# A change to a kernel

A Trainium2 kernel in raw Bass. Each change is traced through the code before it is run; then its result is given, and at the end why.

## The inputs

From the reference program:

~~~python
D_MODEL = 1024
BATCH = 1
SEQ = 512
DEPTH = 2
CTX_LEN = 256
GRID_W = 64
HEAD_DIM = 64
N_HEADS_A = 8
N_KV_A = 2
N_HEADS_B = 8
N_KV_B = 2
WINDOW = 128
BLOCK = 128
D_FF = -(-8 * D_MODEL // (3 * 256)) * 256
ROPE_THETA = 10000.0
NORM_EPS = 1e-6
NEG_INF = -1e30
Q_A = N_HEADS_A * HEAD_DIM
KV_A = N_KV_A * HEAD_DIM
Q_B = N_HEADS_B * HEAD_DIM
KV_B = N_KV_B * HEAD_DIM
IN_SIZES = (Q_A, KV_A, KV_A, Q_B, KV_B, KV_B, D_MODEL, D_MODEL)
IN_COLS = Q_A + 2 * KV_A + Q_B + 2 * KV_B + 2 * D_MODEL
ROPE_BASE = 10000.0
RW_HEADS = 4
RW_HEAD_DIM = 64
RW_DIM = RW_HEADS * RW_HEAD_DIM
RW_DECAY_RANK = 32
RW_A_RANK = 32
RW_V_RANK = 32
RW_GATE_RANK = 64
RW_GN_EPS = 64e-5
RW_IN = 3 * RW_DIM + RW_DECAY_RANK + RW_A_RANK + RW_GATE_RANK
RET_HEADS = 4
RET_HEAD_DIM = 64
RET_DIM = RET_HEADS * RET_HEAD_DIM
RET_CHUNK = 128
RET_IN = 4 * RET_DIM
MLA_HEADS = 8
MLA_NOPE = 64
MLA_ROPE = 32
MLA_V = 64
MLA_Q_RANK = 384
MLA_KV_RANK = 256
MLA_DIM = MLA_HEADS * MLA_V
ATTN_BLOCK = 128
def setup_inputs(seed=0):
    out = dict(first_inputs(seed))
    for name, value in second_inputs(seed + 1).items():
        if name != "x":
            out[name + "_2"] = value
    return out
def setup_inputs(seed=0):
    import zlib
    import numpy as np
    out = dict(_drawn_inputs(seed))
    spreads = {}
    factors = {'b_ada': 2.802,
     'norm1_g': 8.0,
     'norm2_g': 4.044,
     'q_norm_g': 8.0,
     'k_norm_g': 8.0,
     'sink_a': 8.0,
     'rw_w2_2': 3.706,
     'rw_a0_2': 3.879,
     'rw_k_k_2': 3.875,
     'rw_gn_w_2': 2.873,
     'rw_gn_b_2': 8.0,
     'rw_v0_2': 200.0,
     'mla_q_norm_2': 7.486,
     'mla_kv_norm_2': 4.463,
     'rw_v1_2': 8.0,
     'rw_v2_2': 8.0}
    for name, (base, spread) in spreads.items():
        noise = np.random.default_rng([zlib.crc32(name.encode()), seed]).standard_normal(out[name].shape)
        drawn = base * np.exp(spread * noise) if base else spread * noise
        out[name] = jnp.asarray(drawn.astype(out[name].dtype))
    for name, factor in factors.items():
        out[name] = (out[name] * factor).astype(out[name].dtype)
    return out
~~~

## The kernel

This version passes the check below. Parts that the changes do not touch are left out, as marked.

~~~python
from contextlib import ExitStack
import numpy as np
# ... lines 3 to 8 stand in the diff
AX_X = mybir.AxisListType.X
P = 128
D = 1024
KD = D // P
S = 512
C = 256
T = S + C
DEPTH = 2
HD = 64
HEADS = 8
GRID_W = 64
BLOCK = 128
DFF = 2816
KF = DFF // P
EPS = 1e-6
# ... lines 24 to 30 stand in the diff
RET_DIM, RET_HEADS = 256, 4
RW_HEADS = 4
RET_SCALE = HD ** -0.5
CHUNK = 64
Q_RANK, KV_RANK, NOPE, ROPE = 384, 256, 64, 32
Z2_R, Z2_K, Z2_V, Z2_L, Z2_RQ, Z2_RK, Z2_RV, Z2_RG, Z2_QL, Z2_KVL, Z2_KR = 0, 2, 4, 6, 7, 9, 11, 13, 15, 18, 20
Z2_TILES = 21
THETA = 10000.0
def col_units(w):
    k, n = w.shape
    kt = k // P
# ... lines 42 to 48 left out
    at = 0
# ... lines 50 to 55 left out
def weight_stream(a):
    out = []
    order = head_order()
    for l in range(DEPTH):
# ... lines 60 to 64 left out
        gate, up = col_units(a["w_ffn_gate"][l]), col_units(a["w_ffn_up"][l])
        out.append(np.stack([gate, up], axis=1).reshape(-1, P, UNIT))
        out.append(col_units(a["w_ffn_down"][l]))
    for l in range(DEPTH):
# ... lines 69 to 81 left out
        for part in range(2):
# ... lines 83 to 85 left out
        gate, up = col_units(a["w_gate_up_2"][l][:, :DFF]), col_units(a["w_gate_up_2"][l][:, DFF:])
        out.append(np.stack([gate, up], axis=1).reshape(-1, P, UNIT))
# ... lines 88 to 91 left out
def small_params(a):
    twice = lambda v: np.concatenate([v, v])[:, None]
    rows = lambda v: np.broadcast_to(v[None, :], (P, v.shape[0]))
    parts = {"final1": columns(a["final_norm_g"]), "final2": columns(a["final_norm_2"])}
# ... lines 96 to 121 left out
    before = i[:, None] < i[None, :]
# ... lines 123 to 138 left out
    before = i[:, None] < i[None, :]
# ... lines 140 to 160 left out
def pack(parts):
    at, where, rows = 0, {}, []
    for name, m in parts.items():
        where[name] = (at, m.shape[1])
        at += m.shape[1]
        rows.append(np.asarray(m, np.float32))
    return np.ascontiguousarray(np.concatenate(rows, axis=1)), where
class Count:
    def __init__(self, sem):
        self.sem, self.base = sem, 0
    def at(self, n):
        return self.base + n
class Chain:
    def __init__(self, sem):
        self.sem, self.base, self.step, self.loop = sem, 0, 0, None
    def link(self, engine, ins):
# ... lines 177 to 179 left out
        engine.wait_ge(self.sem, value if self.loop is None else self.loop + value)
    def enter(self, i, per):
        self.base, self.step = self.base + self.step, 0
        self.loop, self.per = i * per, per
    def leave(self, times):
        assert self.step == self.per, (self.step, self.per)
        self.base, self.step, self.loop = self.base + times * self.per, 0, None
# ... lines 187 to 193 stand in the diff
            if chain:
                chain.enter(i, g.body * links)
            for c in range(g.body):
                emit(i * g.body + c, c, i)
        if chain:
            chain.leave(g.turns)
    for t in range(g.turns * g.body, g.tiles):
# ... lines 201 to 230 stand in the diff
        values_in = count("values_in")
        left_v = count("left_psum_v")
        left_s = count("left_psum_s")
        act_ready = count("act_ready")
# ... lines 235 to 240 left out
        chain_v, chain_s, chain_g = chain("chain_v"), chain("chain_s"), chain("chain_g")
        z = arena[:, :].rearrange("p (n t) -> p n t", t=T)
        hidL = arena[:, 0:KF * S].rearrange("p (n t) -> p n t", t=S)
        hidC = arena[:, KF * S:KF * T].rearrange("p (n t) -> p n t", t=C)
        def col(name, n=0, w=1):
            at, _ = where[name]
            return small[:, at + n:at + n + w]
        def con(name):
            at, n = where1[name]
# ... lines 250 to 256 stand in the diff
            def load(u, c, i):
# ... lines 258 to 264 stand in the diff
            if turns:
                with sync.Fori(0, turns) as i:
                    for c in range(RING):
                        load(sync.snap(i * RING + (first + c)), c, i)
            for c in range(turns * RING, n):
                load(first + c, c, None)
            stream["sent"] = max(first, upto)
# ... lines 272 to 281 stand in the diff
                if i is not None or left_s.base:
                    pe.wait_ge(left_s.sem, t + (left_s.base - 1) if g.on_scalar else left_s.base)
# ... lines 284 to 311 stand in the diff
                sync.dma_start(small[:, :], dram["small"]).then_inc(params_in.sem, 16)
                sync.dma_start(const[:, :], dram["const1"]).then_inc(params_in.sem, 16)
                sync.dma_start(csil[:, :, :], dram["cond"]).then_inc(params_in.sem, 16)
                sync.dma_start(xL[:, :, :], dram["x"]).then_inc(params_in.sem, 16)
                sync.dma_start(xC[:, :, :], dram["ctx"]).then_inc(params_in.sem, 16)
# ... lines 317 to 319 left out
            def _(dve):
                dve.memset(eps[:, 0:1], EPS).then_inc(left_v.sem, 1)
                dve.memset(eps[:, 1:2], 64e-5).then_inc(left_v.sem, 1)
            @block.scalar
            def _(act):
                act.wait_ge(params_in.sem, 80)
                act.activation(csil[:, :, :], csil[:, :, :], ACT.Silu).then_inc(left_s.sem, 1)
# ... lines 327 to 333 stand in the diff
                    load_units(sync, stream["used"] + g.tiles + RING)
                @block.tensor
                def _(pe):
                    u0 = stream["used"]
                    def emit(t, c, i):
                        wait_unit(pe, u0 + c, 1, i)
# ... lines 340 to 350 stand in the diff
                    chain_v.link(dve, ins)
                    for n, name in enumerate(("g1", "g2")):
                        for s in range(2):
                            at = 24 * n + KD
# ... lines 355 to 357 left out
            stream["used"] += g.tiles
# ... lines 359 to 363 left out
        def norm(segs, gain_of, shift_of=None):
            n_seg, total = len(segs), sum(s[1] for s in segs)
            with nc.Block() as block:
                @block.scalar
                def _(act):
# ... lines 369 to 374 left out
                    act.wait_ge(pe_ready.sem, pe_ready.at(KD))
# ... lines 376 to 392 left out
                def _(dve):
                    dve.wait_ge(act_ready.sem, act_ready.at(KD + 1))
# ... lines 395 to 400 left out
            act_ready.base += KD + 1
            pe_ready.base += KD
            vec_ready.base += KD
# ... lines 404 to 413 stand in the diff
                    for g in gemms:
                        gemm_tensor(pe, g)
                        finish_gemm(g)
# ... lines 417 to 432 stand in the diff
                wait_tile(dve, g, t)
                dve.tensor_copy(g.zL[:, bass.ds(t + g.z0, 1), 0:S].rearrange("p a t -> p (a t)"),
                                bank(4 * (c % 2))).then_inc(left_v.sem, 1)
            def scalar(self, act, g, t, c):
                if g.on_scalar:
                    wait_tile(act, g, t)
                    act.activation(z[:, bass.ds(t + g.z0, 1), S:T].rearrange("p a t -> p (a t)"),
                                   bank(4 * (c % 2) + 1, C), ACT.Copy).then_inc(left_s.sem, 1)
# ... lines 441 to 447 stand in the diff
        def heads_norm_rope(l):
            both = l == 0
            copies = [(v, n) for v in range(2) for n in range(T // P)]
            normed = [(Z_KB, "kg", 0, T)] + [(Z_QB + j, "qg", 0, T if both else S) for j in range(4)]
            turned = [Z_KA] + [Z_QA + j for j in range(4)] + [Z_KB] + [Z_QB + j for j in range(4)]
            with nc.Block() as block:
# ... lines 454 to 479 left out
                def _(act):
                    def square(m):
# ... lines 482 to 484 left out
                        act.activation(work[:, m % 2, a:b], z[:, tile, a:b], ACT.Square).then_inc(act_ready.sem, 1)
                    for m, (v, n) in enumerate(copies):
                        act.wait_ge(values_in.sem, values_in.at(m + 1))
                        act.activation(vtok[:, n, v * P:v * P + P], bank(4 + m % 2, P),
                                       ACT.Copy).then_inc(left_s.sem, 1)
                    square(0)
                    square(1)
                    for m, (tile, g, a, b) in enumerate(normed):
# ... lines 493 to 496 left out
                        act.activation(rstd[:, m % 2, a:b], ps[:, at:at + b - a], ACT.Sqrt,
                                       bias=eps[:, 0:1]).then_inc(act_second.sem, 1)
# ... lines 499 to 501 left out
                def _(dve):
# ... lines 503 to 508 left out
                    for m, tile in enumerate(turned):
# ... lines 510 to 512 left out
                        dve.tensor_tensor(tmp[:, m % 2, 0:S], bank(4 + m % 2), con("sin1"), ALU.mult).then_inc(left_v.sem, 1)
                @block.gpsimd
                def _(pool):
                    for m, tile in enumerate(turned):
# ... lines 517 to 519 left out
                        pool.tensor_tensor(z[:, tile, 0:S], z[:, tile, 0:S], tmp[:, m % 2, 0:S],
                                           ALU.add).then_inc(pool_ready.sem, 1)
# ... lines 522 to 532 left out
        def attention(tasks, scale):
            n = len(tasks)
            T_AT, O_AT = 2048, 2048 + 896
            with nc.Block() as block:
# ... lines 537 to 567 left out
                def _(dve):
                    for i in range(n + 3):
# ... lines 570 to 574 left out
                        if i < n:
                            t, b, st = tasks[i], (i % 2) * 1024, stat[:, i % 4, :]
                            dve.wait_ge(scores_in.sem, scores_in.at(i + 1))
                            for at, mask in t["masks"]:
                                part = ps[:, b + at:b + at + P]
# ... lines 580 to 598 left out
                def _(act):
                    for i in range(n + 1):
# ... lines 601 to 610 left out
                        if 0 <= i - 1 < n:
# ... lines 612 to 616 left out
                            act.activation(tmp[:, j % 2, 0:t["keys"]], ps[:, b:b + t["keys"]], ACT.Copy).then_inc(turned_out.sem, 1)
# ... lines 618 to 642 left out
                                      "values": [v_of(0, m) for m in ctx_tiles + near], "base": base,
# ... lines 644 to 653 left out
                                          "values": [v_of(branch, m) for m in ctx_tiles],
                                          "y": hC[row, 4 * branch + pair, n * P:n * P + P]})
            return tasks
        class Merge:
            links, beside = 1, True
            def scalar(self, act, g, t, c):
                width = S + C * (len(g.segs) - 1)
                for z0 in (Z_GA, Z_GB):
                    gate = z[:, bass.ds(t + z0, 1), 0:width].rearrange("p a t -> p (a t)")
                    ins = act.activation(gate, gate, ACT.Sigmoid)
                ins.then_inc(act_ready.sem, 1)
            def vector(self, dve, g, t, c):
                wait_tile(dve, g, t)
# ... lines 667 to 673 stand in the diff
                chain_v.link(dve, ins)
                width = S + C * (len(g.segs) - 1)
                gate = z[:, bass.ds(t + Z_GA, 1), 0:width].rearrange("p a t -> p (a t)")
                dve.tensor_tensor(gate, gate, tmp[:, 0, 0:width], ALU.add).then_inc(left_v.sem, 1)
        class Residual:
            links, scalar = 0, None
            def __init__(self, gate):
# ... lines 681 to 687 stand in the diff
                ins.then_inc(left_v.sem, 1)
        class Swiglu:
            links, beside = 0, False
# ... lines 691 to 713 stand in the diff
            norm(segs1(True), lambda k, s: gain[:, 0, k, s:s + 1], lambda k, s: mod[:, k, s:s + 1])
# ... lines 715 to 730 stand in the diff
        v_first = hC[:, 0:4, :].rearrange("p (a b) t -> p a (b t)", a=2)
        def con2(name):
            at, n = where2[name]
            return arena[:, CONST2 + at:CONST2 + at + n]
# ... lines 735 to 739 left out
        def trig_tables():
# ... lines 741 to 747 left out
            turns, red = tmp[:, 1, 0:S], rstd[:, 1, 0:S]
            with nc.Block() as block:
                @block.sync
                def _(sync):
                    sync.dma_start(arena[:, CONST2:], dram["const2"]).then_inc(params_in.sem, 16)
# ... lines 753 to 783 left out
        def rwkv_prepare(l):
# ... lines 785 to 788 left out
            u0 = stream["used"]
            slot = u0 % RING
            slot2 = (u0 + 1) % RING
            with nc.Block() as block:
# ... lines 793 to 796 left out
                def _(pe):
                    wait_unit(pe, u0)
                    pe.wait_ge(low_in.sem, low_in.at(1))
                    for n in range(6):
                        mm = pe.matmul(bank(n), ring[:, slot, n * P:n * P + P], z2[:, Z2_L, :], start=True, stop=True)
                    if l > 0:
                        pe.wait_ge(shifted.sem, shifted.at(3))
# ... lines 804 to 810 stand in the diff
                        pe.wait_ge(low_out.sem, low_out.at(1))
# ... lines 812 to 818 stand in the diff
                        mm = pe.matmul(bank(2 + n), con("sum_head"), t0[:, n, :], start=True, stop=True)
                    mm.then_inc(kk_sum.sem, 1)
# ... lines 821 to 825 left out
                def _(act):
                    act.wait_ge(shifted.sem, shifted.at(1))
# ... lines 828 to 834 stand in the diff
                    if l > 0:
                        act.activation(rstd[0:RW_V, 0, 0:S], ps[0:RW_V, 6 * BANK:7 * BANK], ACT.Copy).then_inc(v_in.sem, 1)
                    for n in range(2):
                        ins = act.activation(W_A[:, n, :], bank(2 + n), ACT.Sigmoid, bias=col(f"a0{l}", n))
                    ins.then_inc(low_out.sem, 1)
                    for n in range(2):
# ... lines 841 to 847 stand in the diff
                        ins.then_inc(v_out.sem, 1)
                    act.wait_ge(kk_root.sem, kk_root.at(1))
                    act.activation(t0, W_KK, ACT.Square).then_inc(kk_sq.sem, 1)
                    act.wait_ge(kk_root.sem, kk_root.at(2))
                    act.activation(rstd[:, :, 0:S], rstd[:, :, 0:S], ACT.Sqrt).then_inc(kk_sq.sem, 1)
# ... lines 853 to 856 left out
                def _(dve):
                    link = lambda ins: chain_v.link(dve, ins)
                    for m, tile in enumerate(order):
# ... lines 860 to 862 left out
                        dve.scalar_tensor_tensor(x, d, col(f"mu{l}", tile), x, ALU.mult,
                                                 ALU.add).then_inc(shifted.sem, 1)
# ... lines 865 to 894 left out
                    dve.tensor_tensor(t0, W_L, W_LW, ALU.subtract).then_inc(expo_in.sem, 2)
# ... lines 896 to 904 left out
                    for n in range(2):
                        by_chunk = W_L[:, n, :].rearrange("p (c t) -> p c t", t=CHUNK)
                        end = by_chunk[:, :, CHUNK - 1:CHUNK].to_broadcast([P, S // CHUNK, CHUNK])
# ... lines 908 to 914 left out
                    link(dve.tensor_tensor(K, K, t1, ALU.mult))
            stream["used"] += n_units_here
# ... lines 917 to 924 stand in the diff
            "rhs_in", "rhs_out", "sa_in", "sa_out", "state_in", "state_out"))
        def rwkv_scan(l):
            tiles = S // P
# ... lines 928 to 934 left out
            part = square(tmp[:, 0, 0:512])
# ... lines 936 to 950 left out
            with nc.Block() as block:
                @block.tensor
                def _(pe):
                    def products(n, a, half, left, right):
# ... lines 955 to 960 left out
                    def matrices(n, step):
                        if step == 0:
# ... lines 963 to 966 left out
                            products(n, 0, 1, alpha, beta).then_inc(prod_in.sem, 1)
                            products(n, 2, 0, kappa, alpha)
                            products(n, 2, 1, beta, rho).then_inc(prod_in.sem, 1)
                            pe.wait_ge(prod_out.sem, prod_out.at(3 * n + 1))
                            products(n, 0, 0, kappa, rho).then_inc(prod_in.sem, 1)
# ... lines 972 to 1061 left out
                def _(pool):
                    for n in range(tiles):
                        pool.wait_ge(prod_out.sem, prod_out.at(3 * n + 1))
                        for step in range(1, 6):
                            done = 5 * n + step
                            last = 5 * n if step < 3 else done - 2
# ... lines 1068 to 1214 left out
        def rotate(tiles, rows, rot, cos, sin, block_after=None):
# ... lines 1216 to 1241 left out
        def retention(l):
# ... lines 1243 to 1246 left out
            squares, root, gate = work[:, :, 0:S], rstd[:, :, 0:S], z2[:, Z2_RG:Z2_RG + 2, :]
            y = tmp[:, :, 0:S]
            with nc.Block() as block:
# ... lines 1250 to 1282 left out
                def _(act):
                    act.activation(gate, gate, ACT.Silu)
                    for m in range(S // P):
                        act.wait_ge(ret_v.sem, ret_v.at(m + 1))
                        act.activation(v_t[:, m, :], bank(6 + m % 2, 2 * P), ACT.Copy).then_inc(ret_vout.sem, 1)
# ... lines 1288 to 1291 left out
                    act.activation(root, ps[:, 0:2 * BANK].rearrange("p (a t) -> p a t", a=2), ACT.Sqrt,
                                   bias=eps[:, 0:1]).then_inc(ret_end.sem, 1)
# ... lines 1294 to 1313 left out
        def latents(l):
            groups = [(Z2_QL, Q_RANK, "qn"), (Z2_KVL, KV_RANK, "kvn")]
            with nc.Block() as block:
                @block.scalar
                def _(act):
# ... lines 1319 to 1322 left out
                    for m, (tile, rank, g) in enumerate(groups):
                        act.wait_ge(lat_sum.sem, lat_sum.at(m + 1))
                        act.activation(rstd[:, m, 0:S], bank(m), ACT.Sqrt, bias=eps[:, 0:1], scale=D / rank).then_inc(lat_root.sem, 1)
# ... lines 1326 to 1350 left out
        def up_projections(l):
            u0 = stream["used"]
            QK = NOPE + ROPE
            last = {HEADS - 1: 3, 2 * HEADS - 1: 4, 2 * HEADS + S // P - 1: 5}
            n_tiles = 2 * HEADS + S // P
            def tile_bank(n, rows=P):
# ... lines 1357 to 1363 stand in the diff
                if n < HEADS:
                    return engine_copy(q_m[0:QK, n, :], tile_bank(n, QK))
# ... lines 1366 to 1368 left out
            with nc.Block() as block:
# ... lines 1370 to 1373 left out
                def _(pe):
                    for n in range(n_tiles):
                        if n >= 8:
                            pe.wait_ge((up_out_v, up_out_s)[n % 2].sem, (up_out_v, up_out_s)[n % 2].at((n - 8) // 2 + 1))
                        if n == 0:
                            for k in range(3):
                                wait_unit(pe, u0 + k)
                        if n == HEADS:
                            wait_unit(pe, u0 + 3)
                        if n == 2 * HEADS:
                            wait_unit(pe, u0 + 4)
                        for k in range(3 if n < HEADS else 2):
# ... lines 1386 to 1388 left out
                            elif n < 2 * HEADS:
                                at = 512 * k + NOPE * (n - HEADS)
                                mm = pe.matmul(tile_bank(n, NOPE), ring[:, (u0 + 3) % RING, at:at + NOPE],
                                               z2[:, Z2_KVL + k, :], start=(k == 0), stop=(k == 1))
                            else:
                                m = n - 2 * HEADS
# ... lines 1395 to 1403 stand in the diff
                def _(dve):
                    for n in range(0, n_tiles, 2):
# ... lines 1406 to 1408 left out
                def _(act):
                    for n in range(1, n_tiles, 2):
                        wait_up(act, n)
                        take(n, lambda out, src: act.activation(out, src, ACT.Copy)).then_inc(up_out_s.sem, 1)
# ... lines 1413 to 1416 left out
        def mla(l):
# ... lines 1418 to 1421 left out
            with nc.Block() as block:
# ... lines 1423 to 1427 left out
                def _(act):
                    act.activation(k_m[NOPE:QK, HEADS // 2:HEADS, :], shared, ACT.Copy).then_inc(spread.sem, 1)
# ... lines 1430 to 1440 left out
        L = [(0, S, xL, hL, 0)]
        trig_tables()
        params_in.base += 32
        trig_in.base += 4
# ... lines 1445 to 1451 stand in the diff
            rwkv_scan(l)
# ... lines 1453 to 1459 stand in the diff
        with nc.Block() as block:
            @block.sync
            def _(sync):
                sync.dma_start(dram["out"], xL[:, :, :]).then_inc(out_sent.sem, 16)
# ... lines 1464 to 1482 left out
def kernel(**inputs):
    import concourse.bacc as bacc
    from concourse.bass_utils import run_bass_kernel_spmd
    arrays, where, where1, where2 = laid_out(inputs)
# ... lines 1487 to 1490 left out
~~~

## The check

Each version is built for the chip and then run in the instruction-level simulator with its race detector on. The run must end, and the outputs must be finite and agree with the reference within bounds. A version can fail by a data race, a semaphore race, a deadlock, NaN or inf, wrong values, a read of memory that it has not written, or a refusal by the build. The simulator fills memory that was never written with NaN and refuses most reads of bytes that still belong to an earlier tile.

## Change 1, to the kernel above

~~~diff
--- before.py
+++ after.py
@@ -3,6 +3,7 @@
 import concourse.bass as bass
 from concourse import mybir
 F32 = mybir.dt.float32
+F32R = mybir.dt.float32r
 I32 = mybir.dt.int32
 ALU = mybir.AluOpType
 ACT = mybir.ActivationFunctionType
@@ -24,7 +25,8 @@
 NEG = -1e30
 BANK = 512
 UNIT = 1024
-RING = 6
+RING = 4
+SPLIT = 2
 Z_KA, Z_VA, Z_KB, Z_VB, Z_QA, Z_QB, Z_GA, Z_GB = 0, 1, 2, 3, 4, 8, 12, 20
 Z_TILES = 28
 RW_DIM, RW_DECAY, RW_A, RW_V, RW_GATE = 256, 32, 32, 32, 64
@@ -187,7 +189,7 @@
 class Gemm:
     def __init__(self, tiles, body, units, parts, segs):
         self.tiles, self.body, self.units, self.parts, self.segs = tiles, body, units, parts, segs
-        self.turns = tiles // body if tiles // body >= 2 else 0
+        self.turns = (tiles - 2) // body if (tiles - 2) // body >= 2 else 0
 def for_tiles(engine, g, emit, chain=None, links=0):
     if g.turns:
         with engine.Fori(0, g.turns) as i:
@@ -201,30 +203,48 @@
         emit(t, t, None)
 def build(nc, dram, where, where1, where2, n_units):
     with ExitStack() as ctx:
-        def sb(name, shape, dt=F32):
-            return ctx.enter_context(nc.sbuf_tensor(name, shape, dt))
         def count(name):
             return Count(ctx.enter_context(nc.semaphore(name)))
         def chain(name):
             return Chain(ctx.enter_context(nc.semaphore(name)))
-        ring = sb("ring", [P, RING, UNIT])
-        xL, xC = sb("xL", [P, KD, S]), sb("xC", [P, KD, C])
-        hL, hC = sb("hL", [P, KD, S]), sb("hC", [P, KD, C])
-        arena = sb("arena", [P, Z_TILES * T])
-        small = sb("small", [P, sum(n for _, n in where.values())])
-        const = sb("const", [P, sum(n for _, n in where1.values())])
-        mod = sb("mod", [P, 48, 2])
-        gain = sb("gain", [P, 2, KD, 2])
-        csil = sb("csil", [P, KD, 2])
-        eps = sb("eps", [P, 2])
-        work = sb("work", [P, 2, T])
-        rstd = sb("rstd", [P, 2, T])
-        tmp = sb("tmp", [P, 2, T])
-        vtok = sb("vtok", [P, T // P, 2 * P])
-        stat = sb("stat", [P, 4, 8])
+        place = {"end": (nc.sbuf_base + 31) // 32 * 32}
+        def at(name, shape, offset=None, dt=F32):
+            if offset is None:
+                offset = place["end"]
+                place["end"] += -(-4 * int(np.prod(shape[1:])) // 32) * 32
+            return nc.alloc_sbuf_tensor_at(name, shape, dt, offset=offset, align_bytes=32), offset
+        ring, _ = at("ring", [P, RING, UNIT])
+        xL, _ = at("xL", [P, KD, S])
+        xC, _ = at("xC", [P, KD, C])
+        hL, h_at = at("hL", [P, KD, S])
+        hC, _ = at("hC", [P, KD, C])
+        low, _ = at("low", [P, KD * T], h_at, F32R)
+        high, high_at = at("high", [P, KD * T], None, F32R)
+        arena, arena_at = at("arena", [P, Z_TILES * T])
+        arena_r, _ = at("arena_r", [P, Z_TILES * T], arena_at, F32R)
+        small, _ = at("small", [P, sum(n for _, n in where.values())])
+        const, _ = at("const", [P, sum(n for _, n in where1.values())])
+        mod, _ = at("mod", [P, 48, 2])
+        gain, _ = at("gain", [P, 2, KD, 2])
+        csil, _ = at("csil", [P, KD, 2])
+        eps, _ = at("eps", [P, 2])
+        stat, _ = at("stat", [P, 4, 8])
+        decay_end, _ = at("decay_end", [P, 2, S // CHUNK])
+        tmp, _ = at("tmp", [P, 2, T])
+        work, work_at = at("work", [P, 2, T])
+        rstd, _ = at("rstd", [P, 2, T])
+        vtok, _ = at("vtok", [P, T // P, 2 * P])
+        w_high, _ = at("w_high", [P, SPLIT, UNIT], work_at, F32R)
+        w_low, w_low_at = at("w_low", [P, SPLIT, UNIT], work_at + 4 * SPLIT * UNIT, F32R)
+        assert w_low_at + 4 * SPLIT * UNIT <= place["end"] <= nc.sbuf_usable_end
+        state, _ = at("state", [P, 2, P], high_at)
         ps = ctx.enter_context(nc.psum_tensor("ps", [P, 8 * BANK], F32))
         landed = [count(f"unit_landed{n}") for n in range(RING)]
-        unit_used = count("unit_used")
+        unit_free = count("unit_free")
+        unit_high = count("unit_high")
+        split_used = count("split_used")
+        high_ready = count("high_ready")
+        low_ready = count("low_ready")
         params_in = count("params_in")
         out_sent = count("out_sent")
         consts_set = count("consts_set")
@@ -250,7 +270,7 @@
             return const[:, at:at + n]
         def bank(n, w=BANK):
             return ps[:, n * BANK:n * BANK + w]
-        stream = {"used": 0, "sent": 0}
+        stream = {"used": 0, "sent": 0, "split": 0}
         def load_units(sync, upto):
             first, upto = stream["sent"], min(upto, n_units)
             weights = dram["weights"]
@@ -258,7 +278,7 @@
                 slot = (first + c) % RING
                 src = weights[bass.ds(u, 1)].rearrange("a p c -> (a p) c") if i is not None else weights[u]
                 if i is not None or u >= RING:
-                    sync.wait_ge(unit_used.sem, u - RING + 1)
+                    sync.wait_ge(unit_free.sem, u - RING + 1)
                 sync.dma_start(ring[:, slot, :], src).then_inc(landed[slot].sem, 16)
             n = upto - first
             turns = n // RING if first >= RING and n // RING >= 2 else 0
@@ -272,10 +292,39 @@
         def wait_unit(pe, u, turns=0, i=None):
             value = 16 * (u // RING + 1)
             pe.wait_ge(landed[u % RING].sem, value if i is None else i * (16 * turns) + value)
+        def split_unit(act, dve, v, u, c, i, turns):
+            slot, place = (stream["split"] + c) % SPLIT, (stream["used"] + c) % RING
+            if act:
+                wait_unit(act, stream["used"] + c, turns, i)
+                if i is not None or stream["split"] + c >= SPLIT:
+                    act.wait_ge(split_used.sem, v + (stream["split"] + 1 - SPLIT))
+                act.activation(w_high[:, slot, :], ring[:, place, :], ACT.Copy).then_inc(unit_high.sem, 1)
+            if dve:
+                dve.wait_ge(unit_high.sem, v + (stream["split"] + 1))
+                dve.tensor_tensor(w_low[:, slot, :], ring[:, place, :], w_high[:, slot, :].bitcast(F32),
+                                  ALU.subtract).then_inc(unit_free.sem, 1)
+        def split_first(act, dve, gemms):
+            tiles = gemms[0].split
+            for k, parts in enumerate(tiles):
+                if k in (0, 4):
+                    split_unit(act, dve, k // 4, k // 4, k // 4, None, 0)
+                for src, hi, lo in parts:
+                    if act:
+                        ins = act.activation(hi, src, ACT.Copy)
+                if act:
+                    ins.then_inc(high_ready.sem, 1)
+                if dve:
+                    dve.wait_ge(high_ready.sem, high_ready.at(k + 1))
+                    for src, hi, lo in parts:
+                        ins = dve.tensor_tensor(lo, src, hi.bitcast(F32), ALU.subtract)
+                    ins.then_inc(low_ready.sem, 1)
+        def split_ahead(act, dve, g, t, c, i):
+            for j in range(2, 2 + g.units):
+                if i is not None or g.first + c * g.units + j < g.total:
+                    split_unit(act, dve, t * g.units + (g.first + j), None, g.first + c * g.units + j, i,
+                               g.body * g.units // RING)
         def gemm_tensor(pe, g):
-            u0, per_turn = stream["used"], g.body * g.units // RING
             assert not g.turns or (g.body * g.units) % RING == 0
-            g.u0 = u0
             def emit(t, c, i):
                 if i is not None or left_v.at(t) >= 2:
                     pe.wait_ge(left_v.sem, t + (left_v.base - 1))
@@ -284,28 +333,55 @@
                 seen = set()
                 for p, part in enumerate(g.parts):
                     for n, (unit, kt, k) in enumerate(part):
-                        u = u0 + c * g.units + unit
-                        if u not in seen:
-                            seen.add(u)
-                            wait_unit(pe, u, per_turn, i)
-                        for s, x, width in g.segs:
-                            mm = pe.matmul(bank(4 * (c % 2) + 2 * p + s, width), ring[:, u % RING, kt * P:kt * P + P],
-                                           x[:, k, :], start=(n == 0), stop=(n == len(part) - 1))
+                        v = g.first + c * g.units + unit
+                        if v not in seen:
+                            seen.add(v)
+                            pe.wait_ge(unit_free.sem, t * g.units + (stream["used"] + g.first + unit + 1))
+                        if c == 0 and g.first == 0:
+                            pe.wait_ge(low_ready.sem, low_ready.at(k + 1))
+                        slot = (stream["split"] + v) % SPLIT
+                        hi_w, lo_w = (w[:, slot, kt * P:kt * P + P] for w in (w_high, w_low))
+                        products = [(w, x) for w, x in ((hi_w, 1), (hi_w, 2), (lo_w, 1))]
+                        for m, (w, x) in enumerate(products):
+                            for s, width in g.segs:
+                                mm = pe.matmul(bank(4 * (c % 2) + 2 * p + s, width), w, g.split[k][s][x],
+                                               start=(n == 0 and m == 0), stop=(n == len(part) - 1 and m == 2))
                         last_of_unit = not any(q[0] == unit for q in part[n + 1:]) and not any(
                             q[0] == unit for later in g.parts[p + 1:] for q in later)
                         if last_of_unit:
-                            mm.then_inc(unit_used.sem, 1)
+                            mm.then_inc(split_used.sem, 1)
             for_tiles(pe, g, emit)
-            stream["used"] += g.tiles * g.units
         def wait_tile(engine, g, t):
-            engine.wait_ge(unit_used.sem, t * g.units + (g.u0 + g.units))
+            engine.wait_ge(split_used.sem, t * g.units + (stream["split"] + g.first + g.units))
         def finish_gemm(g):
             left_v.base += g.tiles
             if g.on_scalar:
                 left_s.base += g.tiles
         K8 = [[(0, k, k) for k in range(KD)]]
-        def segments(both, L, Cc):
-            return [(0, L, S), (1, Cc, C)] if both else [(0, L, S)]
+        def segments(both):
+            return [(0, S), (1, C)] if both else [(0, S)]
+        CONST2 = Z_TILES * T - sum(n for _, n in where2.values())
+        hiL = high[:, 0:KD * S].rearrange("p (k t) -> p k t", t=S)
+        hiC = high[:, KD * S:].rearrange("p (k t) -> p k t", t=C)
+        loL = low[:, 0:KD * S].rearrange("p (k t) -> p k t", t=S)
+        loC = low[:, KD * S:].rearrange("p (k t) -> p k t", t=C)
+        def split_h(both, L, Cc):
+            return [[(L[:, k, :], hiL[:, k, :], loL[:, k, :])] +
+                    ([(Cc[:, k, :], hiC[:, k, :], loC[:, k, :])] if both else []) for k in range(KD)]
+        def split_hidden(both):
+            spans = [arena_r[:, n:n + S] for n in range(KF * T if both else KF * S, (Z_TILES * T if both else CONST2) - S + 1, S)]
+            spans += [high[:, n:n + S] for n in range(0, KD * T, S)]
+            after = max(0, KF - len(spans))
+            spans += [low[:, n * S:n * S + S] for n in range(after)]
+            at_c = after * S
+            out = []
+            for k in range(KF):
+                out.append([(hidL[:, k, :], spans[k], arena_r[:, k * S:k * S + S])])
+                if both:
+                    lo_at = KF * S + k * C
+                    out[k].append((hidC[:, k, :], low[:, at_c + k * C:at_c + k * C + C], arena_r[:, lo_at:lo_at + C]))
+            assert not both or at_c + KF * C <= KD * T
+            return out
         with nc.Block() as block:
             @block.sync
             def _(sync):
@@ -327,7 +403,7 @@
                 act.wait_ge(left_s.sem, 1)
         left_v.base, left_s.base, params_in.base = 2, 1, 80
         def adaln(l):
-            g = Gemm(48, 6, 1, K8, None)
+            g = Gemm(48, 4, 1, K8, None)
             with nc.Block() as block:
                 @block.sync
                 def _(sync):
@@ -340,11 +416,11 @@
                         for k in range(KD):
                             mm = pe.matmul(ps[:, bass.ds(t * 2, 2)], ring[:, (u0 + c) % RING, k * P:k * P + P],
                                            csil[:, k, :], start=(k == 0), stop=(k == KD - 1))
-                        mm.then_inc(unit_used.sem, 1)
+                        mm.then_inc(unit_free.sem, 1)
                     for_tiles(pe, g, emit)
                 @block.vector
                 def _(dve):
-                    dve.wait_ge(unit_used.sem, stream["used"] + g.tiles)
+                    dve.wait_ge(unit_free.sem, stream["used"] + g.tiles)
                     by_seg = bank(0, 96).rearrange("p (n s) -> p n s", s=2)
                     for s in range(2):
                         ins = dve.tensor_tensor(mod[:, :, s], by_seg[:, :, s], col(f"b_ada{l}", 0, 48), ALU.add)
@@ -404,10 +480,15 @@
         def segs1(both):
             return [(0, S, xL, hL, 0)] + ([(S, C, xC, hC, 1)] if both else [])
         def project(gemms, evict, end=None):
+            total = sum(g.tiles * g.units for g in gemms)
+            first = 0
+            for g in gemms:
+                g.first, g.total = first, total
+                first += g.tiles * g.units
             with nc.Block() as block:
                 @block.sync
                 def _(sync):
-                    load_units(sync, stream["used"] + sum(g.tiles * g.units for g in gemms) + RING)
+                    load_units(sync, stream["used"] + total + RING)
                 saved = left_v.base, left_s.base
                 @block.tensor
                 def _(pe):
@@ -417,16 +498,28 @@
                 left_v.base, left_s.base = saved
                 @block.vector
                 def _(dve):
+                    split_first(None, dve, gemms)
                     for g in gemms:
-                        for_tiles(dve, g, lambda t, c, i: evict.vector(dve, g, t, c), chain_v, evict.links)
+                        def emit(t, c, i):
+                            split_ahead(None, dve, g, t, c, i)
+                            evict.vector(dve, g, t, c)
+                        for_tiles(dve, g, emit, chain_v, evict.links)
                         finish_gemm(g)
                 left_v.base, left_s.base = saved
                 @block.scalar
                 def _(act):
+                    split_first(act, None, gemms)
                     for g in gemms:
-                        if evict.scalar and (g.on_scalar or evict.beside):
-                            for_tiles(act, g, lambda t, c, i: evict.scalar(act, g, t, c))
+                        def emit(t, c, i):
+                            split_ahead(act, None, g, t, c, i)
+                            if evict.scalar:
+                                evict.scalar(act, g, t, c)
+                        for_tiles(act, g, emit)
                         finish_gemm(g)
+            stream["used"] += total
+            stream["split"] += total
+            high_ready.base += len(gemms[0].split)
+            low_ready.base += len(gemms[0].split)
         class ToZ:
             links, beside = 0, False
             def vector(self, dve, g, t, c):
@@ -441,7 +534,8 @@
         def input_projection(l):
             gemms = []
             for z0, tiles, both in ((Z_KA, 4, True), (Z_QA, 24, l == 0)):
-                g = Gemm(tiles, 6, 1, K8, segments(both, hL, hC))
+                g = Gemm(tiles, 4, 1, K8, segments(both))
+                g.split = split_h(True, hL, hC)
                 g.z0, g.on_scalar, g.zL = z0, both, z
                 gemms.append(g)
             project(gemms, ToZ())
@@ -667,7 +761,7 @@
                 dve.wait_ge(act_ready.sem, t + act_ready.at(1))
                 dve.wait_ge(left_v.sem, t + left_v.base)
                 for part, z0, dst in ((0, Z_GA, None), (1, Z_GB, tmp)):
-                    for s, _, w in g.segs:
+                    for s, w in g.segs:
                         gate = z[:, bass.ds(t + z0, 1), s * S:s * S + w].rearrange("p a t -> p (a t)")
                         out = gate if dst is None else tmp[:, 0, s * S:s * S + w]
                         ins = dve.tensor_tensor(out, gate, bank(4 * (c % 2) + 2 * part + s, w), ALU.mult)
@@ -681,7 +775,7 @@
                 self.gate = gate
             def vector(self, dve, g, t, c):
                 wait_tile(dve, g, t)
-                for s, _, w in g.segs:
+                for s, w in g.segs:
                     x = (xL, xC)[s][:, bass.ds(t, 1), :].rearrange("p a t -> p (a t)")
                     gate = 1.0 if self.gate is None else mod[:, bass.ds(t + self.gate, 1), s]
                     ins = dve.scalar_tensor_tensor(x, bank(4 * (c % 2) + s, w), gate, x, ALU.mult, ALU.add)
@@ -691,23 +785,23 @@
             def scalar(self, act, g, t, c):
                 wait_tile(act, g, t)
                 act.wait_ge(left_v.sem, t + (left_v.base - 1))
-                for s, _, w in g.segs:
+                for s, w in g.segs:
                     ins = act.activation(tmp[:, c % 2, s * S:s * S + w], bank(4 * (c % 2) + s, w), ACT.Silu)
                 ins.then_inc(left_s.sem, 1)
             def vector(self, dve, g, t, c):
                 dve.wait_ge(left_s.sem, t + left_s.at(1))
-                for s, _, w in g.segs:
+                for s, w in g.segs:
                     out = (hidL, hidC)[s][:, bass.ds(t, 1), :].rearrange("p a t -> p (a t)")
                     ins = dve.tensor_tensor(out, tmp[:, c % 2, s * S:s * S + w], bank(4 * (c % 2) + 2 + s, w), ALU.mult)
                 ins.then_inc(left_v.sem, 1)
-        def gemm(tiles, body, units, parts, segs, on_scalar=False):
+        def gemm(tiles, body, units, parts, segs, split, on_scalar=False):
             g = Gemm(tiles, body, units, parts, segs)
-            g.on_scalar = on_scalar
+            g.split, g.on_scalar = split, on_scalar
             return g
         def mlp(both, gate):
-            project([gemm(KF, 6, 2, [[(0, k, k) for k in range(KD)], [(1, k, k) for k in range(KD)]],
-                          segments(both, hL, hC), True)], Swiglu())
-            project([gemm(KD, 2, 3, [[(k // 8, k % 8, k) for k in range(KF)]], segments(both, hidL, hidC))], Residual(gate))
+            project([gemm(KF, 2, 2, [[(0, k, k) for k in range(KD)], [(1, k, k) for k in range(KD)]],
+                          segments(both), split_h(both, hL, hC), True)], Swiglu())
+            project([gemm(KD, 4, 3, [[(k // 8, k % 8, k) for k in range(KF)]], segments(both), split_hidden(both))], Residual(gate))
         for l in range(DEPTH):
             both = l == 0
             adaln(l)
@@ -715,16 +809,14 @@
             input_projection(l)
             heads_norm_rope(l)
             attention(tasks1(l), HD ** -0.5)
-            project([gemm(KD, 6, 1, [[(0, k, k) for k in range(4)], [(0, 4 + k, 4 + k) for k in range(4)]],
-                          segments(both, hL, hC))], Merge())
+            project([gemm(KD, 4, 1, [[(0, k, k) for k in range(4)], [(0, 4 + k, 4 + k) for k in range(4)]],
+                          segments(both), split_h(both, hL, hC))], Merge())
             act_ready.base += KD
-            project([gemm(KD, 6, 1, K8, segments(both, z[:, Z_GA:Z_GB, 0:S], z[:, Z_GA:Z_GB, S:T]))], Residual(16))
+            project([gemm(KD, 4, 1, K8, segments(both), split_h(both, z[:, Z_GA:Z_GB, 0:S], z[:, Z_GA:Z_GB, S:T]))], Residual(16))
             norm(segs1(both), lambda k, s: gain[:, 1, k, s:s + 1], lambda k, s: mod[:, 24 + k, s:s + 1])
             mlp(both, 40)
         norm([(0, S, xL, xL, 0)], lambda k, s: col("final1", k))
         Z2 = Z2_TILES * S
-        n_const2 = sum(n for _, n in where2.values())
-        CONST2 = Z_TILES * T - n_const2
         assert KF * S <= CONST2 and Z2 + 6 * 2 * S <= CONST2
         z2 = arena[:, 0:Z2].rearrange("p (n t) -> p n t", t=S)
         cos_ret, sin_ret, cos_mla, sin_mla = (xC[:, 2 * n:2 * n + 2, :].rearrange("p a t -> p (a t)") for n in range(4))
@@ -804,7 +896,7 @@
                         for n in range(2):
                             mm = pe.matmul(ps[0:RW_V, 6 * BANK:7 * BANK], ring[:, slot, 768 + RW_V * n:768 + RW_V * n + RW_V],
                                            V[:, n, :], start=(n == 0), stop=(n == 1))
-                    mm.then_inc(unit_used.sem, 1)
+                    mm.then_inc(unit_free.sem, 1)
                     if l > 0:
                         wait_unit(pe, u0 + 1)
                         pe.wait_ge(v_in.sem, v_in.at(1))
@@ -812,7 +904,7 @@
                         for n in range(2):
                             mm = pe.matmul(bank(n), ring[0:RW_V, slot2, n * P:n * P + P], rstd[0:RW_V, 0, 0:S],
                                            start=True, stop=True)
-                        mm.then_inc(unit_used.sem, 1)
+                        mm.then_inc(unit_free.sem, 1)
                     pe.wait_ge(kk_sq.sem, kk_sq.at(1))
                     pe.wait_ge(low_out.sem, low_out.at(3))
                     for n in range(2):
@@ -828,7 +920,7 @@
                     low = z2[:, Z2_L, :]
                     act.activation(low[0:RW_DECAY, :], low[0:RW_DECAY, :], ACT.Tanh)
                     act.activation(low[64:128, :], low[64:128, :], ACT.Sigmoid).then_inc(low_in.sem, 1)
-                    act.wait_ge(unit_used.sem, u0 + 1)
+                    act.wait_ge(unit_free.sem, u0 + 1)
                     for n in range(2):
                         ins = act.activation(W_LW[:, n, :], bank(n), ACT.Sigmoid, bias=col(f"w0{l}", n))
                     ins.then_inc(low_out.sem, 1)
@@ -841,7 +933,7 @@
                         ins = act.activation(W_G[:, n, :], bank(4 + n), ACT.Copy)
                     ins.then_inc(low_out.sem, 1)
                     if l > 0:
-                        act.wait_ge(unit_used.sem, u0 + 2)
+                        act.wait_ge(unit_free.sem, u0 + 2)
                         act.wait_ge(shifted.sem, shifted.at(7))
                         for n in range(2):
                             ins = act.activation(t1[:, n, :], bank(n), ACT.Sigmoid, bias=col(f"v0{l}", n))
@@ -917,8 +1009,6 @@
             for c, n in ((low_in, 1), (low_out, 3), (v_in, int(l > 0)), (v_out, int(l > 0)), (kk_sq, 2), (kk_sum, 1), (kk_root, 2),
                          (bonus_in, 1), (bonus_sum, 1), (expo_in, 4), (expo_out, 4), (shifted, 7)):
                 c.base += n
-        decay_end = sb("decay_end", [P, 2, S // CHUNK])
-        state = sb("state", [P, 2, P])
         prod_in, prod_out, tok_in, tok_out, part_in, part_out, level_in, level_out, mask_out = (count(n) for n in (
             "prod_in", "prod_out", "tok_in", "tok_out", "part_in", "part_out", "level_in", "level_out", "mask_out"))
         rhs_in, rhs_out, sa_in, sa_out, state_in, state_out = (count(n) for n in (
@@ -1357,7 +1447,7 @@
                 return ps[0:rows, (n % 8) * BANK:(n % 8 + 1) * BANK]
             def wait_up(engine, n):
                 if n in last:
-                    engine.wait_ge(unit_used.sem, u0 + last[n])
+                    engine.wait_ge(unit_free.sem, u0 + last[n])
                 else:
                     engine.wait_ge(up_in.sem, up_in.at(n + 1 - sum(m < n for m in last)))
             def take(n, engine_copy):
@@ -1395,9 +1485,9 @@
                                 mm = pe.matmul(tile_bank(n), z2[:, Z2_KVL + k, m * P:m * P + P],
                                                ring[:, (u0 + 4) % RING, 512 * k:512 * k + 512], start=(k == 0), stop=(k == 1))
                             if n == HEADS - 1:
-                                mm.then_inc(unit_used.sem, 1)
+                                mm.then_inc(unit_free.sem, 1)
                         if n in last and n != HEADS - 1:
-                            mm.then_inc(unit_used.sem, 1)
+                            mm.then_inc(unit_free.sem, 1)
                         elif n not in last:
                             mm.then_inc(up_in.sem, 1)
                 @block.vector
@@ -1445,7 +1535,7 @@
         trig_out.base += 4
         for l in range(DEPTH):
             norm(L, lambda k, s: col(f"attn{l}", k))
-            g = gemm(Z2_TILES, 6, 1, K8, segments(False, hL, hC))
+            g = gemm(Z2_TILES, 4, 1, K8, segments(False), split_h(False, hL, hC))
             g.z0, g.zL = 0, z2
             project([g], ToZ())
             rwkv_prepare(l)
@@ -1453,7 +1543,7 @@
             rwkv_finish(l)
             retention(l)
             mla(l)
-            project([gemm(KD, 6, 1, K8, segments(False, hL, hC))], Residual(None))
+            project([gemm(KD, 4, 1, K8, segments(False), split_h(False, hL, hC))], Residual(None))
             norm(L, lambda k, s: col(f"ffn{l}", k))
             mlp(False, None)
         norm([(0, S, xL, xL, 0)], lambda k, s: col("final2", k))
~~~

### Trace

1. Inventory, in diff order.
 - `F32R`, `RING = 4`, `SPLIT = 2`; `turns` from `(tiles - 2) // body`.
 - Placement through `at()`: `low` over hL/hC, `arena_r` over arena, `w_high`/`w_low` over work, rstd and vtok, `state` over `high`. New semaphores `unit_free`, `unit_high`, `split_used`, `high_ready`, `low_ready`.
 - `load_units` waits on `unit_free`. New `split_unit`, `split_first`, `split_ahead`. `gemm_tensor` issues three products per k. `split_h` and `split_hidden` are new.
 - adaln body 4. `project` splits on ACT and DVE. Segment tuples shorten, bodies change, `unit_used` is renamed in the rwkv and MLA parts, and `decay_end`/`state` move.

2. Placement. w_high is 2*1024*4 = 8192 B at work_at, and w_low is the next 8192 B. work, rstd and vtok are 6144 B each, 18432 B together, so the pair ends inside vtok. `tmp` is placed before `work` and stays outside, which matters because Merge and Swiglu use tmp during a project. norm uses work/rstd, and the printed attention code uses vtok, in other blocks. No overlap is live.

3. Does the total fit? ring 16384, x 24576, h 24576, high 24576, arena 86016, tmp+work+rstd+vtok 24576 give 200704 B. mod 384, gain 128, csil 64, eps 32, stat 128 and decay_end 64 bring 201504 B. The Trainium skill's SBUF page gives about 208 KiB usable, leaving about 11,300 B for small and const. Their widths are in left-out lines, so the total cannot be formed. Visible, among others, are sin1 (2048 B), a probable cosine table and a 512 B matrix (`sum_head`). This remains a risk.

4. Names. `def at` in build is shadowed by local `at` in `col`, `con`, adaln and attention. `low` in rwkv_prepare is local to its function. `CONST2` now precedes its uses. `sb` has no printed use left.

5. Ring and loops. A body must advance whole rings: 4*1, 2*2, 4*3 are multiples of 4. adaln: 46//4 = 11 turns, 44 tiles, then 4. Input: 4 tiles unrolled, then 24 with 5 turns. FFN up: 20//2 = 10 turns, then 2. z2: 19//4 = 4 turns, then 5. Down: 6//4 = 1, so unrolled. Body*units is even, so SPLIT slots repeat, and body itself is even, so bank parity c%2 holds.

6. Does `split_ahead` run past the end inside a loop, where it has no bound? The last looped tile is at most tiles-3. With units=1 it reaches t+2 <= tiles-1; with units=2, 2t+3 <= 2*tiles-3. Unrolled tiles have `< g.total`. Across the two input gemms, unit 4 is split at tile 2 of the first; the second starts with first=4 and j=2, unit 6, after tile 3 of the first split unit 5. Each unit is split once.

7. Slot reuse. Unit v on ACT waits `split_used >= split+v-1`, so v-2 has been multiplied. DVE waits `unit_high >= split+v+1`, then writes w_low and increments `unit_free`. PE waits `unit_free >= used+v+1`. Thus ring reads by ACT and DVE both precede the reload through `unit_free`, and w_low is ordered transitively behind split_used. The landed wait moved from PE to ACT; DVE inherits it through unit_high.

8. Do the engines lock? Down projection, units=3: `split_first` supplies units 0,1. At t=0, unit 2 waits for unit 0, unit 3 for unit 1, unit 4 for unit 2; all belong to PE tile 0, which needs no eviction. At t=1, units 5,6,7 need 3,4,5, in tile 1. At tile n the newest requirement is 3n+2, still tile n; its bank needs tile n-2 evicted, and DVE did so earlier. Units=2 needs 2t and 2t+1; units=1 needs t. In Swiglu, ACT splits before Silu and DVE splits before waiting left_s, in matching order. No cycle.

9. Counts. `last_of_unit` fires once per unit: in Merge only in part 1, in down at k = 7, 15, 21. `wait_tile` asks split+first+(t+1)*units, all units of the tile. unit_free rises by DVE in projects and by PE elsewhere, with blocks between. Its value equals stream["used"]. After the project, used and split are both raised by total; high_ready and low_ready rise by 8 or 22.

10. PE operand readiness. `c == 0 and g.first == 0` waits low_ready for each k, and low_ready follows high_ready on DVE. Later tiles and the second gemm follow in PE order. Products are hi*hi, hi*lo, lo*hi: start only at n=0,m=0, stop at the end. One group per bank: banks 4*(c%2)+2p+s differ by segment and part.

11. In-place lows. `loL`/`loC` lie exactly over hL/hC, and DVE reads src and writes lo at the same address after ACT took hi. h is not read again by the printed code before being rewritten. For the gate projection src is z and the low half goes into dead h.

12. split_hidden. both=True: arena from 16896 to 21504 gives 9 spans, high gives 12, so after=1; low uses 512 + 22*256 = 6144 = KD*T, exact. both=False: could it destroy `v_first` in hC or const2? The assertion `Z2 + 12*S <= CONST2` makes CONST2 >= 16896, hence (16896-11264)/512 = 11 spans at least; 11+12 = 23 >= 22, so after=0 and low is untouched. The range bound `CONST2 - S + 1` keeps spans below const2. split_h(False) writes loL only, so v_first survives. The trig tables are in xC, also untouched.

13. ACT eviction is now called whenever `evict.scalar` exists. ToZ.scalar tests g.on_scalar; Swiglu always has it True; Merge is beside; Residual is None. No extra left_s increment.

14. up_projections takes 5 units with RING=4. Unit u0+4 shares slot u0 and waits `unit_free >= u0+1`. At n=7 the increment is inside the k loop, so k=0 frees slot u0 and PE later waits at n=16. Its n<HEADS matmul and the loader's extent are left out; the initial wait covers units u0 to u0+2, and the rest is not guessed at.

15. `state` over `high`: no printed code touches high between the z2 project and the scan's end. Its initialisation is left out, but a second layer already found stale bytes there before the change.

16. Legality. Both matmul operands are F32R, written as F32R by ACT or DVE; DVE reads hi through `.bitcast(F32)`. fp32 output goes to PSUM. Outputs are at most 512 columns, one bank. The Trainium skill does not say how a builder treats a float32r output; nothing printed refuses it. Three products retain the precision.

17. Weighing: no ordering or value fault was found. The riskiest access is w_low and the ring slot being recycled, closed by the unit_high / unit_free / split_used waits; next is v_first beside `low`, closed by the CONST2 assertion. Residual risks are the unseen SBUF total and the left-out loader. The forecast is that it should pass.

Verdict before the run: it passes the check (chance of passing: 80 in 100).

### Result

The version passed the check.

## Why change 1 passed

A near version failed with a data race:

~~~text
RaceCondition: Single-core race (core 0)
READ(high_55) without proper synchronization with prior op WRITE(high_55) which is Activation instruction #469, but this READ is only synchronized with Activation instructions through #468.
Prior Instruction I-6930 : ACT Activation out=[dt.float32r@high_55_set:[[6144, 128], [1, 512]]] in=[dt.float32@hL_52_set:[[4096, 128], [1, 512]], 0, 1, 0] func=ActivationFunctionType.Copy 
[cut]
~~~

From that version to this one:

~~~diff
--- before.py
+++ after.py
@@ -338,5 +338,5 @@
                             seen.add(v)
                             pe.wait_ge(unit_free.sem, t * g.units + (stream["used"] + g.first + unit + 1))
-                        if i is None and t == 0 and g.first == 0:
+                        if c == 0 and g.first == 0:
                             pe.wait_ge(low_ready.sem, low_ready.at(k + 1))
                         slot = (stream["split"] + v) % SPLIT
~~~

The place most easily broken is the first PE read of the split activations. ACT writes `hi`, DVE writes `lo`, and PE must not read either before `low_ready`. The wait on `unit_free` covers only the weights. `split_first` issues `split_unit` for k = 0 before the Copy into `high`, so that wait reaches back only to the weight copy.

The line that holds it is `if c == 0 and g.first == 0:` before `pe.wait_ge(low_ready.sem, low_ready.at(k + 1))`. In a `Fori`, `c` is a Python number while `t` is a register value and `i` is not None. The wait is therefore emitted in the body's first tile; in later trips its constant value is already met. DVE waits for `high_ready` first, so `low_ready` covers both halves.

The near version's `i is None and t == 0` drops the wait wherever the first gemm is looped. The 4-tile input gemm, (4-2)//4 = 0 turns, keeps it. The FFN up gemm, (22-2)//2 = 10 turns, loses it. The message names the write, `high_55` from `hL_52` by Activation #469, with synchronisation only through #468. #468 is likely the `w_high` copy just before it and the reader likely a matmul; that instruction is cut. The rule comes from the code and the message: a `unit_free` count says nothing of the later `hi` copy.

The trace in hindsight. The forecast was right. Step 10 decided it: it quotes `c == 0 and g.first == 0` and ties `low_ready` to `high_ready`, though it does not separate looped from unrolled gemms, which is exactly where the near version differs. Step 17 ranks ring and `w_low` recycling as riskiest instead. Recounted: 200704 and 201504 B, about 11,300 B left, turns 11, 5, 10 and 4, spans 9 + 12 and at least 11 + 12. Step 3 (widths of `small` and `const`), step 14 (loader extent) and step 15 (initialisation of `state`) rested on left-out lines; the pass settles those doubts for the build and simulator, as it does the float32r acceptance in step 16. The precision claim there was a guess, settled only within the check's bounds.

To carry over. When operands are produced once before a gemm that may run in a hardware loop, check that the consumer's readiness wait is emitted for the looped form too, and that it covers the activations and not only the weights.
